# A change to a kernel

A Trainium2 kernel in Tile. Each change is traced through the code before it is run; then its result is given, and at the end why.

## The inputs

From the reference program:

~~~python
D_MODEL = 1024
BATCH = 1
SEQ = 2048
DEPTH = 1
CHUNK = 64
SUB_CHUNK = 16
N_SUB = CHUNK // SUB_CHUNK
N_MEM = 256
M_HEADS = 4
M_DK = 128
M_DV = 128
M_QK = M_HEADS * M_DK
M_WIDTH = M_HEADS * M_DV
CONV_W = 4
G_HEADS = 4
G_DK = 64
G_DV = 128
G_QK = G_HEADS * G_DK
G_WIDTH = G_HEADS * G_DV
G_RANK = 16
G_TAU = 16.0
MIX_WIDTH = M_WIDTH + G_WIDTH
X_HEADS = 4
X_DH = D_MODEL // X_HEADS
D_FF = 4 * D_MODEL
ALPHA = (2.0 * DEPTH) ** 0.25
BETA = (8.0 * DEPTH) ** -0.25
LN_EPS = 1e-5
IN_SIZES = (M_QK, M_QK, M_WIDTH, M_WIDTH, M_HEADS, M_HEADS, G_QK, G_QK, G_WIDTH, G_WIDTH, G_RANK)
IN_COLS = sum(IN_SIZES)
IN_SPLITS = tuple(int(s) for s in np.cumsum(IN_SIZES)[:-1])
kernel_name = "hymba_mlstm_gla_deepnorm_memxattn"
_first_inputs = setup_inputs
_narrow_inputs = setup_inputs
~~~

The reference program's inputs, by name, type and shape:

~~~text
x: float32 [1, 2048, 1024]
mem: float32 [1, 256, 1024]
ln_in_g: float32 [1024]
ln_in_b: float32 [1024]
w_in: float32 [1, 1024, 3608]
conv_w: float32 [1, 4, 1024]
conv_b: float32 [1, 1024]
m_i_bias: float32 [1, 4]
m_f_bias: float32 [1, 4]
m_norm_g: float32 [1, 512]
g_lr_w: float32 [1, 16, 256]
g_lr_b: float32 [1, 256]
g_norm_g: float32 [1, 512]
w_out: float32 [1, 1024, 1024]
ln1_g: float32 [1, 1024]
ln1_b: float32 [1, 1024]
x_wq: float32 [1, 1024, 1024]
x_wk: float32 [1, 1024, 1024]
x_wv: float32 [1, 1024, 1024]
x_wo: float32 [1, 1024, 1024]
ln2_g: float32 [1, 1024]
ln2_b: float32 [1, 1024]
w_ff1: float32 [1, 1024, 4096]
w_ff2: float32 [1, 4096, 1024]
ln3_g: float32 [1, 1024]
ln3_b: float32 [1, 1024]
~~~

## The kernel

This version passes the check below. Parts that the changes do not touch are left out, as marked.

~~~python
from contextlib import ExitStack
import numpy as np
import concourse.bass as bass
from concourse import bass_isa, mybir
from concourse._compat import with_exitstack
from concourse.masks import make_identity
F32 = mybir.dt.float32
F16 = mybir.dt.float16
I32 = mybir.dt.int32
U8 = mybir.dt.uint8
AF = mybir.ActivationFunctionType
ALU = mybir.AluOpType
AX = mybir.AxisListType
P = 128
T = 2048
D = 1024
KC = D // P
NT = T // P
TB = 512
# ... lines 20 to 51 left out
def layer_kernel(ctx: ExitStack, tc, a, out):
# ... lines 53 to 55 left out
    sm = ctx.enter_context(tc.tile_pool(name="sm", bufs=3))
    wst = ctx.enter_context(tc.tile_pool(name="wst", bufs=1))
# ... lines 58 to 73 left out
    h0_d = [dram.tile([P, D], F32, name=f"h0_d{i}") for i in range(NT)]
    ah2_d = [dram.tile([P, D], F32, name=f"ah2_d{i}") for i in range(NT)]
    y_d = [dram.tile([CPB, P, 8, 2, P], F16, name=f"y_d{b}") for b in range(NB)]
    h2_d = [dram.tile([P, 7, D], F16, name=f"h2_d{i}") for i in range(NT // 2)]
    w1_d = [dram.tile([4, P, 2048], F16, name=f"w1_d{j}") for j in range(NJ)]
    w2_d = [dram.tile([2, P, 2048], F16, name=f"w2_d{j}") for j in range(NJ)]
# ... lines 80 to 82 left out
    wqk_d = [dram.tile([2, P, 2048], F16, name=f"wqk_d{h}") for h in range(4)]
    vo_d = [dram.tile([2, P, 2048], F16, name=f"vo_d{h}") for h in range(4)]
    def pow2(mx, name, k=1, bufs=4, pool=None, bits=14):
        pool = pool or sm
        e = sm.tile([P, k], I32, name="p2e")
        n = sm.tile([P, k], I32, name="p2n")
        s = pool.tile([P, k], I32, name=f"{name}_s", bufs=bufs)
        v = pool.tile([P, k], I32, name=f"{name}_i", bufs=bufs)
        nc.vector.tensor_scalar(e, mx.bitcast(I32), EXP_FIELD, None, ALU.bitwise_and)
        nc.vector.tensor_scalar(n, e, float(64 << 23), -1.0, ALU.max, ALU.mult)
        nc.vector.tensor_scalar(s, n, float((254 + bits) << 23), None, ALU.add)
        nc.vector.tensor_scalar(v, e, float(64 << 23), float(bits << 23), ALU.max, ALU.subtract)
        return s.bitcast(F32), v.bitcast(F32)
# ... lines 96 to 107 left out
    def all_max(mx):
        r = sm.tile([P, 1], F32, name="amx")
        nc.gpsimd.partition_all_reduce(r, mx, P, bass_isa.ReduceOp.absmax)
        return r
# ... lines 112 to 118 left out
    def split_with(stg, s, hi, lo, pool=False):
        if pool:
            nc.scalar.activation(stg, stg, AF.Copy, scale=s)
            nc.scalar.copy(hi, stg)
            nc.gpsimd.tensor_tensor(lo, stg, hi, ALU.subtract)
        else:
            nc.scalar.activation(hi, stg, AF.Copy, scale=s)
            nc.vector.scalar_tensor_tensor(lo, stg, s, hi, ALU.mult, ALU.subtract)
    def w_pair(pool=None):
        pool = pool or wsp
        return pool.tile([P, 2048], F16, name="whi"), pool.tile([P, 2048], F16, name="wlo")
    def prep(src, inv_other=None, pool=False, stg=None, pair=None):
        stg = load_stage(src, stg)
        mx = sm.tile([P, 1], F32, name="wmx")
        hi, lo = pair or w_pair()
        absmax(mx, stg)
        s, v = pow2(all_max(mx), "w", bufs=10)
        split_with(stg, s, hi, lo, pool)
# ... lines 137 to 140 left out
        return hi, lo, v
# ... lines 142 to 147 left out
    def gb_load(pool, g, b, name):
        gt = pool.tile([P, D], F32, name=f"g_{name}")
        bt = pool.tile([P, D], F32, name=f"b_{name}")
# ... lines 151 to 153 left out
    def ln_scale(gt, bt, name, bits=14):
# ... lines 155 to 159 left out
        s, inv = pow2(bd, name, bufs=1, pool=const, bits=bits)
        nc.scalar.activation(gt, gt, AF.Copy, scale=s)
        nc.scalar.activation(bt, bt, AF.Copy, scale=s)
# ... lines 163 to 165 left out
    def layer_norm(x, gt, bt, spread=False):
        st = sm.tile([P, 2, 6], F32, name="st")
        mv = sm.tile([P, 2], F32, name="mv")
        rs = sm.tile([P, 2], F32, name="rs")
        for i in range(2):
            nc.vector.bn_stats(st[:, i, :], x[:, i * 512:(i + 1) * 512])
        nc.vector.bn_aggr(mv, st.rearrange("p a b -> p (a b)"))
        nc.vector.tensor_scalar(rs[:, 0:1], mv[:, 1:2], EPS, None, ALU.add)
        nc.gpsimd.tensor_tensor(rs[:, 1:2], rs[:, 0:1], mhalf[:, 0:1], ALU.pow)
        if spread:
            nm = sm.tile([P, 1], F32, name="amx")
            nc.vector.scalar_tensor_tensor(nm, mv[:, 0:1], -1.0, rs[:, 1:2], ALU.mult, ALU.mult)
            nc.scalar.activation(x, x, AF.Identity, scale=rs[:, 1:2], bias=nm)
# ... lines 179 to 181 left out
        nc.vector.scalar_tensor_tensor(x, x, mv[:, 0:1], gt, ALU.subtract, ALU.mult)
        nc.vector.scalar_tensor_tensor(x, x, rs[:, 1:2], bt, ALU.mult, ALU.add)
    def hilo(x, hs, scale):
        nc.scalar.activation(hs[:, 0], x, AF.Copy, scale=scale)
        nc.vector.scalar_tensor_tensor(hs[:, 1], x, scale, hs[:, 0], ALU.mult, ALU.subtract)
# ... lines 187 to 195 left out
    with ExitStack() as actx:
# ... lines 197 to 199 left out
        hT = [slab([P, CPB, 2, KC, P], F16) for b in range(2)]
        pxctx, p1ctx = ExitStack(), ExitStack()
        px = pxctx.enter_context(tc.tile_pool(name="px", bufs=1, reuse_waits="tile", side="right"))
        p1 = p1ctx.enter_context(tc.tile_pool(name="p1", bufs=1, reuse_waits="tile", side="right"))
        est = slab([P, 2, 2048], F32)
        ew = slab([P, 4, 2048], F16)
        gt, bt = gb_load(p1, a["ln_in_g"], a["ln_in_b"], "in")
        inv_h0, ai_h0 = ln_scale(gt, bt, "h0")
        def ln_in(i):
            x = p1.tile([P, D], F32, name="x", bufs=NX)
            nc.sync.dma_start(x, a["x"][i * P:(i + 1) * P, :])
            layer_norm(x, gt, bt)
            b, ii = divmod(i, CPB)
            hs = p1.tile([P, 2, D], F16, name="hs", bufs=NHS)
            hilo1(x, hs, nc.vector)
            to_T(hT[b][:, ii].rearrange("p s k t -> p (s k) t"), hs.rearrange("p s d -> p (s d)"))
# ... lines 216 to 218 left out
        wg_h = p1.tile([P, KC, 48], F16, name="wg_h")
        wg_l = p1.tile([P, KC, 48], F16, name="wg_l")
        gmx = sm.tile([P, 1], F32, name="wmx")
        absmax(gmx, wg)
        s_wg, v_wg = pow2(all_max(gmx), "wg", bufs=1, pool=const)
# ... lines 224 to 240 left out
        s_ym, inv_ym = pow2(bm2, "ym", bufs=1, pool=const)
        def gates(b):
# ... lines 243 to 246 left out
            nc.scalar.activation(gs, pg[0:48, :], AF.Copy, scale=inv_g[0:48])
# ... lines 248 to 252 left out
        def inproj_fm(b, w, n0, dst, scale):
            pq = ps_mm()
            hi, lo = (t.rearrange("p (k n) -> p k n", k=KC) for t in w)
            mm3(pq, [(hi[:, k, n0:n0 + P], lo[:, k, n0:n0 + P], hT[b][:, :, 0, k, :], hT[b][:, :, 1, k, :])
                     for k in range(KC)])
            nc.scalar.activation(dst, pq, AF.Copy, scale=scale)
        def inproj_tm(b, w, cb):
            hi, lo = (t.rearrange("p (k n) -> p k n", k=KC) for t in w)
            for u in range(2):
                pv = ps_mm()
                for v in range(2):
                    i = u * 2 + v
                    mm3(pv[:, v * 256:(v + 1) * 256],
                        [(hT[b][:, i, 0, k, :], hT[b][:, i, 1, k, :], hi[:, k, :], lo[:, k, :]) for k in range(KC)])
# ... lines 267 to 273 left out
        def m_inproj(h, b, w):
            (qh, ql, qv), (vh, vl, vv) = w
            qk = []
            for j in range(2):
# ... lines 278 to 291 left out
                qk.append(cv)
# ... lines 293 to 295 left out
            def cb(u, pv):
                nc.scalar.activation(v1[:, u * 2:u * 2 + 2, 0:P], pv[:, :, 0:P], AF.Copy, scale=vv)
                nc.scalar.activation(sg[:, u * 2:u * 2 + 2, :], pv[:, :, P:2 * P], AF.Sigmoid, scale=vv)
# ... lines 299 to 302 left out
        def gate_math():
# ... lines 304 to 312 left out
            nc.scalar.activation(y, y, AF.Exp, scale=-1.0)
# ... lines 314 to 393 left out
        def m_rec(h, b, blk, u):
# ... lines 395 to 417 left out
            st = sm.tile([P, CPB, 6], F32, name="mst", bufs=2)
            mv = sm.tile([P, CPB, 2], F32, name="mmv")
            for c in range(CPB):
                nc.vector.bn_stats(st[:, c], num[:, c, 0:P])
                nc.vector.bn_aggr(mv[:, c], st[:, c])
# ... lines 423 to 426 left out
            t1 = sm.tile([P, CPB], F32, name="mt1")
            nc.vector.tensor_tensor(t1, r, r, ALU.mult)
            nc.vector.tensor_tensor(t1, t1, mv[:, :, 1], ALU.mult)
            nc.vector.tensor_scalar(t1, t1, EPS, None, ALU.add)
            t2 = sm.tile([P, CPB], F32, name="mt2")
            nc.gpsimd.tensor_tensor(t2, t1, mhalf[:, 0:CPB], ALU.pow)
            nc.vector.scalar_tensor_tensor(t2, t2, s_ym, r, ALU.mult, ALU.mult)
            y = rk[0].tile([P, CPB, P], F32, name="y", bufs=1)
            for c in range(CPB):
                nc.vector.tensor_scalar(y[:, c], num[:, c, 0:P], mv[:, c, 0:1], t2[:, c:c + 1], ALU.subtract, ALU.mult)
            nc.vector.tensor_tensor(y, y, sg, ALU.mult)
            y_out(h, b, y)
        def y_out(h, b, y):
            yh = rk[0].tile([P, CPB, 2, P], F16, name="yh")
# ... lines 441 to 470 left out
        def g_inproj(p, b, w):
# ... lines 472 to 482 left out
            def cbv(u, pv):
                for j in range(2):
                    nc.scalar.activation(vs[j][:, u * 2:u * 2 + 2, :], pv[:, :, j * P:(j + 1) * P], AF.Copy, scale=vv)
            def cbg(u, pv):
                for j in range(2):
                    nc.scalar.activation(zg[j][:, u * 2:u * 2 + 2, :], pv[:, :, j * P:(j + 1) * P], AF.Silu, scale=gv)
# ... lines 489 to 499 left out
            s_t, i_t = pow2(bd, "gy", k=CPB)
# ... lines 501 to 503 left out
        def g_gate(u):
# ... lines 505 to 510 left out
            t1 = p2.tile([P, TB], F32, name="t1")
            bc = p2.tile([P, TB], F32, name="bc", bufs=2)
            nc.vector.tensor_scalar(t1, pz, G["glb"][:, p:p + 1], 0.0, ALU.add, ALU.min)
            nc.scalar.activation(bc, pz, AF.Abs, bias=G["glb"][:, p:p + 1])
            nc.scalar.activation(bc, bc, AF.Exp, scale=-1.0)
            nc.scalar.activation(bc, bc, AF.Ln, bias=1.0)
            nc.gpsimd.tensor_tensor(t1, t1, bc, ALU.subtract)
            for c in range(CPB):
                cs = slice(c * P, (c + 1) * P)
                nc.vector.tensor_tensor_scan(bc[:, cs], G["one"], t1[:, cs], 0.0, ALU.mult, ALU.add)
            bcs[u] = bc
        def g_rec(p, b, blk, u):
# ... lines 523 to 526 left out
            for li_, m in enumerate(LEVELS):
# ... lines 528 to 536 left out
                nc.scalar.activation(x, x, AF.Exp, scale=0.0625)
                nc.vector.tensor_tensor(x4[:, :, 1], x4[:, :, 1], q4[:, :, 1], ALU.mult)
                nc.gpsimd.tensor_tensor(x4[:, :, 0], x4[:, :, 0], k4[:, :, 0], ALU.mult)
                xh = p2.tile([P, TB], F16, name="lxh", bufs=3)
                xl = p2.tile([P, TB], F16, name="lxl", bufs=3)
# ... lines 542 to 564 left out
            nc.scalar.activation(e0, bc, AF.Exp, scale=0.0625)
# ... lines 566 to 572 left out
            nc.scalar.activation(kg, kg, AF.Exp, scale=0.0625)
# ... lines 574 to 626 left out
        def x_mem():
# ... lines 628 to 630 left out
            s, v = pow2(all_max(mx), "mem", bufs=1, pool=const)
            hi = px.tile([P, 2048], F16, name="mem_h")
            lo = px.tile([P, 2048], F16, name="mem_l")
            split_with(stg, s, hi, lo)
            xm["v"] = (hi.rearrange("p (k n) -> p k n", k=KC), lo.rearrange("p (k n) -> p k n", k=KC), v)
# ... lines 636 to 648 left out
        def x_a(n):
            h, side = divmod(n, 2)
            mh, ml, mv = xm["v"]
# ... lines 652 to 658 left out
            nc.scalar.activation(kf, pk, AF.Copy, scale=w1[2])
            mx = sm.tile([P, 1], F32, name="kmx")
            absmax(mx, kf)
            s, v = pow2(all_max(mx), "kf")
            kh = px.tile([P, 2, 256], F16, name="kh")
            kl = px.tile([P, 2, 256], F16, name="kl")
# ... lines 665 to 668 left out
        def x_b(n):
# ... lines 670 to 673 left out
            if wo_:
                hi, lo = (wo_.tile([P, 2048], F16, name=f"xo{j}", bufs=1) for j in range(2))
            else:
                hi, lo = w_pair()
            for u in range(4):
# ... lines 679 to 690 left out
                nc.scalar.activation(hi[:, us], pw, AF.Copy, scale=float(2.0 ** -23))
                nc.vector.scalar_tensor_tensor(lo[:, us], pw, float(2.0 ** -23), hi[:, us], ALU.mult, ALU.subtract)
            dst = wqk_d[h] if side == 0 else vo_d[h]
            nc.sync.dma_start(dst[0], hi)
            nc.sync.dma_start(dst[1], lo)
        def b_out_weights(bw):
# ... lines 697 to 701 left out
            mx1 = sm.tile([P, 1], F32, name="wmx")
            nc.vector.tensor_tensor(mx1, mx[:, 0:1], mx[:, 1:2], ALU.max)
            s_wo, v_wo = pow2(all_max(mx1), "wo", bufs=1, pool=const)
            for i in (1, 0, 2, 3):
                if i != 1:
                    stg = load_stage(a["w_out"][i])
                hi = bw.tile([P, 2, D], F16, name=f"wo_h{i}")
                lo = bw.tile([P, 2, D], F16, name=f"wo_l{i}")
                s = s_wo
                if i >= 2:
                    mx1 = sm.tile([P, 1], F32, name="wmx")
                    absmax(mx1, stg)
                    s, v = pow2(all_max(mx1), f"wo{i}", bufs=1, pool=const)
                    nc.vector.tensor_scalar(inv_y[:, i - 2], inv_y[:, i - 2], v, None, ALU.mult)
                split_with(stg, s, hi.rearrange("p a b -> p (a b)"), lo.rearrange("p a b -> p (a b)"))
                wo[2 * i] = (hi[:, 0], lo[:, 0])
                wo[2 * i + 1] = (hi[:, 1], lo[:, 1])
# ... lines 719 to 723 left out
        def b_x_weights():
            out = []
            for src, k in ((wqk_d, KC), (vo_d, 2)):
                dst = []
                for h2 in range(2):
                    t = slab([P, 2, 2, k, 2048 // k], F16)
                    for hh in range(2):
                        for s_ in range(2):
                            nc.sync.dma_start(t[:, hh, s_], src[h2 * 2 + hh][s_].rearrange("p (k n) -> p k n", k=k))
                        dst.append([t[:, hh, 0], t[:, hh, 1]])
                out.append(dst)
            return out
        rs_, es_ = {}, {}
        def s1(i, pool):
            yt = wsp.tile([P, 8, 2, P], F16, name="whi")
            to_T(yt.rearrange("p f s t -> p (f s) t"), y_d[i // CPB][i % CPB].rearrange("p f s t -> p (f s t)"))
            r = rr.tile([P, D], F32, name="r") if i % 6 < 2 else pool.tile([P, D], F32, name="r", bufs=4)
            nc.gpsimd.dma_start(r, h0_d[i])
            nc.scalar.activation(r, r, AF.Copy, scale=ai_h0)
# ... lines 743 to 749 left out
            hs = wsp.tile([P, 2, D], F16, name="whi")
            hilo1(r, hs, nc.vector)
            h1T = wsp.tile([P, 2, KC * P], F16, name="wlo")
            to_T(h1T.rearrange("p s (k t) -> p (s k) t", t=P), hs.rearrange("p s d -> p (s d)"))
            nc.scalar.activation(r, r, AF.Copy, scale=ai_h1)
# ... lines 755 to 792 left out
        hT += [slab([P, CPB, 2, KC, P], F16) for b in (2, 3)]
# ... lines 794 to 811 left out
        for u in range(len(units)):
# ... lines 813 to 829 left out
            if nx < 8:
                x_a(nx)
                xa.append(nx)
# ... lines 833 to 835 left out
            if units[u] == ("g", 1, NB - 1):
                gla.close()
                rr = ctx.enter_context(tc.tile_pool(name="rr", bufs=2, reuse_waits="tile", side="right"))
                bw = b2ctx.enter_context(tc.tile_pool(name="bw", bufs=1, reuse_waits="tile", side="right"))
# ... lines 840 to 843 left out
    with ExitStack() as bctx:
# ... lines 845 to 857 left out
        def s2(i):
# ... lines 859 to 863 left out
            for u in range(2):
# ... lines 865 to 874 left out
                for v in range(2):
                    h = u * 2 + v
                    nc.scalar.activation(e[:, h], pp[:, v * 256:(v + 1) * 256], AF.Exp, scale=c4[:, h:h + 1],
# ... lines 878 to 881 left out
            hs = bx.tile([P, 2, D], F16, name="hs2")
            for h in range(4):
                hilo(e[:, h], hs[:, :, h * NMEM:(h + 1) * NMEM], r4[:, h:h + 1])
            pT = bx.tile([P, 2, KC * P], F16, name="pT")
            to_T(pT.rearrange("p s (k t) -> p (s k) t", t=P), hs.rearrange("p s d -> p (s d)"))
            es_[i] = pT
        def s3(i):
# ... lines 889 to 901 left out
            t1, t2, t3, t4 = (fm[:, k * 512:(k + 1) * 512] for k in range(4))
            a0, a1, c0, c1_ = r0[:, 0:512], r0[:, 512:D], r1[:, 0:512], r1[:, 512:D]
            nc.gpsimd.tensor_tensor(t1, c0, a0, ALU.subtract)
            nc.gpsimd.tensor_tensor(t3, c1_, c0, ALU.subtract)
            nc.vector.tensor_tensor(t2, c1_, t1, ALU.subtract)
            nc.vector.tensor_tensor(t4, a1, t2, ALU.subtract)
            for k, src in ((0, r0), (2, c1_), (3, fm[:, 0:D]), (5, fm[:, D:2 * D])):
                n = src.shape[-1] // 512
                hs = bx.tile([P, 2, 2, 512], F16, name="hs3", bufs=2)[:, 0:n]
# ... lines 911 to 914 left out
            for ii, rr in ((i - 1, r0), (i, r1)):
                nc.scalar.activation(rr, rr, AF.Copy, scale=ai_h2)
                nc.gpsimd.dma_start(ah2_d[ii], rr)
        even = [None]
        c1ctx = ExitStack()
        forms, acc = {}, [None] * NT
        ORDER = (0, 4, 5, 3, 1, 2, 6)
        def c_form(t, half, f):
            for p in range(4):
                to_T(t[:, p].rearrange("p s k t -> p (s k) t"), h2_d[half * 4 + p][:, f])
            forms[half, f] = t
        def form_tile(pool, name):
            return pool.tile([P, 4, 2, 4, P], F16, name=name)
        def form_stage(t):
            return t.bitcast(F16).rearrange("p (i s k t) -> p i s k t", i=4, s=2, k=4)
        wv = inv_y.rearrange("p a b -> p (a b)")
        w1t, w2t, stgs, us = {}, {}, [None, None], []
# ... lines 932 to 942 left out
        def w1_tasks(j, stg):
# ... lines 944 to 948 left out
            def bound():
                q["m"] = sm.tile([P, 1], F32, name="wmx")
                sq_bound(q["m"], stg, sh)
            def scale():
                q["s"], v = pow2r(all_max(q["m"]), "w", bufs=10, bits=12)
                nc.vector.tensor_tensor(wv[:, j:j + 1], v, inv_h2, ALU.mult)
            def split_a():
                split_with(stg[:, 0:D], q["s"], ah[:, 0:D], al[:, 0:D])
            def split_b():
                split_with(a22, q["s"], ah[:, D:D + 512], al[:, D:D + 512])
                for d, t in ((2, ah), (3, al)):
                    nc.sync.dma_start(w1_d[j][d][:, 0:1536], t[:, 0:1536])
            def sums_a():
                nc.gpsimd.tensor_tensor(a22, a21, a22, ALU.add)
                nc.gpsimd.tensor_tensor(a21, a11, a21, ALU.subtract)
            def sums_b():
                nc.gpsimd.tensor_tensor(a11, a22, a11, ALU.subtract)
                nc.gpsimd.tensor_tensor(a12, a12, a11, ALU.subtract)
            def split_s():
                nc.scalar.activation(sh, stg, AF.Copy, scale=q["s"])
            def split_l(n):
                ns = slice(n * D, (n + 1) * D)
                nc.vector.scalar_tensor_tensor(sl[:, ns], stg[:, ns], q["s"], sh[:, ns], ALU.mult, ALU.subtract)
                if n == 0:
                    return
                if j + 1 < NJ:
                    w1_load(j + 1)
                for d, t in ((0, sh), (1, sl)):
                    nc.sync.dma_start(w1_d[j][d], t)
            def last():
                split_with(stg, q["s"], sh, sl)
                for d, t in ((0, sh), (1, sl)):
                    nc.sync.dma_start(w1_d[j][d], t)
            return dict(bound=bound, scale=scale, split_a=split_a, split_b=split_b, sums_a=sums_a, sums_b=sums_b,
                        split_s=split_s, split_l=split_l, last=last)
        def w1_load(j):
            nc.sync.dma_start(stgs[0] if j == 0 else stgs[1], a["w_ff"][2 * j])
        def w2_load(j):
            nc.sync.dma_start(stgs[0], a["w_ff"][2 * j + 1])
        def w1_reload(j):
            w1_new(j)
            (sh, sl), (ah, al) = w1t[j]
            for d, t in enumerate((sh, sl, ah[:, 0:1536], al[:, 0:1536])):
                nc.sync.dma_start(t, w1_d[j][d][:, 0:t.shape[-1]])
        def w2_tasks(j):
            stg = stgs[0]
            hi, lo = w2t[j]
            q = {}
            def bound():
                q["m"] = sm.tile([P, 1], F32, name="wmx")
                sq_bound(q["m"], stg, hi)
            def scale():
                q["s"], v = pow2r(all_max(q["m"]), "w", bufs=10)
                nc.vector.tensor_copy(wv[:, NJ + j:NJ + j + 1], v)
            def split():
                split_with(stg, q["s"], hi, lo)
                if j + 1 < NJ:
                    w2_load(j + 1)
                for d, t in ((0, hi), (1, lo)):
                    nc.sync.dma_start(w2_d[j][d], t)
            return dict(bound=bound, scale=scale, split=split)
        def w2_reload(j):
            for d in range(2):
                nc.sync.dma_start(w2t[j][d], w2_d[j][d])
        def ffn1(j, half, extra):
            fs = w1_forms(j)
            def prod(wn, f, odd):
                wh, wl = fs[wn]
                t = forms[half, f]
                bank = ps_o() if odd else ps_mm()
                mm3(bank, [(wh[:, k], wl[:, k], t[:, :, 0, k, :], t[:, :, 1, k, :]) for k in range(4)])
                return bank
            def tasks(k):
                for t in extra.get(k, ()):
                    t()
            c11, u2, u3, c22 = zt
            mx = sm.tile([P, 4], F32, name="zmx")
            def relu2(k):
                nc.scalar.activation(zt[k], zt[k], AF.Relu)
                nc.scalar.activation(zt[k], zt[k], AF.Square, accum_out=mx[:, k:k + 1])
            nc.scalar.copy(c11, prod("A11", 0, 0))
            tasks(0)
            nc.vector.tensor_tensor(u2, prod("S2", 4, 1), c11, ALU.add)
            tasks(1)
            nc.vector.tensor_tensor(u3, prod("S3", 5, 0), u2, ALU.add)
            tasks(2)
            nc.scalar.copy(c22, prod("S1", 3, 1))
            nc.gpsimd.tensor_tensor(u2, u2, c22, ALU.add)
            nc.gpsimd.tensor_tensor(c22, c22, u3, ALU.add)
            tasks(3)
            nc.vector.tensor_tensor(c11, prod("A12", 1, 0), c11, ALU.add)
            relu2(0)
            relu2(3)
            tasks(4)
            nc.vector.tensor_tensor(u2, prod("S4", 2, 1), u2, ALU.add)
            relu2(1)
            tasks(5)
            nc.vector.tensor_tensor(u3, prod("A22", 6, 0), u3, ALU.add)
            relu2(2)
            tasks(6)
            return mx
        def u_tasks(j, mx, u):
            q = {}
# ... lines 1052 to 1064 stand in the diff
            if i == NT:
                b2ctx.close()
                c1 = c1ctx.enter_context(tc.tile_pool(name="c1", bufs=1, reuse_waits="tile", side="right"))
                for f in ORDER[:5]:
                    c_form(form_tile(c1, f"hf{f}"), 0, f)
            if i == 2:
                s2(0)
            if i - 1 < NT:
                s2(i - 1)
            if i == NT:
                za, zb = slab([P, 4096], F32), slab([P, 4096], F32)
                stgs[1] = za[:, 0:2048]
                zt += [za[:, 2048 + k * 512:2560 + k * 512] for k in range(4)]
                for n, f in enumerate(ORDER[5:]):
                    c_form(form_stage(zb[:, n * 2048:(n + 1) * 2048]), 0, f)
                w1_load(1)
            if i == NT + 1:
                mx_0 = ffn1(0, 0, {})
            s3(i - 2)
            if i == NT - 2:
                stgs[0] = wst.tile([P, 2048], F32, name="stg")
                w1_new(0)
                w1_load(0)
                t = w1_tasks(0, stgs[0])
                for k in ("bound", "scale", "split_a", "split_b", "sums_a", "sums_b"):
                    t[k]()
                t["last"]()
    with ExitStack() as cctx:
        cctx.enter_context(c1ctx)
        cc_ = cctx.enter_context(tc.tile_pool(name="cc", bufs=1, reuse_waits="tile"))
# ... lines 1095 to 1109 stand in the diff
            uh, ul, iv = uu
            w2h, w2l = (t.rearrange("p (k n) -> p k n", k=2) for t in w2)
            for n in range(2):
                ns = slice(n * 512, (n + 1) * 512)
                po = ps_s()
                mm3(po, [(uh[:, 2 * f + q, p * P:(p + 1) * P], ul[:, 2 * f + q, p * P:(p + 1) * P], w2h[:, f, ns],
                          w2l[:, f, ns]) for f in range(2)])
# ... lines 1117 to 1132 stand in the diff
                    nc.scalar.activation(x, x, AF.Identity, scale=rs[:, 1:2], bias=nm)
                    nc.gpsimd.tensor_tensor(x, x, g3, ALU.mult)
                    nc.gpsimd.tensor_tensor(x, x, b3_, ALU.add)
                else:
                    nc.vector.scalar_tensor_tensor(x, x, mv[:, 0:1], g3, ALU.subtract, ALU.mult)
                    nc.vector.scalar_tensor_tensor(x, x, rs[:, 1:2], b3_, ALU.mult, ALU.add)
                nc.sync.dma_start(out[ii * P:(ii + 1) * P, :], x)
            return stats, apply
        for ii in range(8):
            c_acc(ii)
        stgs[0] = wst.tile([P, 2048], F32, name="stg")
        w2_load(0)
# ... lines 1145 to 1151 stand in the diff
            t1["bound"]()
            t1["scale"]()
            t1["split_a"]()
            t1["split_b"]()
            t1["sums_a"]()
            t1["sums_b"]()
# ... lines 1158 to 1167 stand in the diff
            slots = None
            for half in range(2):
                for j in range(NJ):
                    if half == 0 and j == 0:
                        continue
                    n += 1
                    ex = {}
                    if half == 0:
                        w2t[j] = [w2s[n % 2][:, k] for k in range(2)]
                        t2 = w2_tasks(j)
                        if j + 1 < NJ:
                            w1_new(j + 1)
# ... lines 1180 to 1187 stand in the diff
                            ex = {0: [lambda: c_form(slots[1], 1, ORDER[1]), t2["bound"], t2["scale"]],
                                  1: [t2["split"], lambda: c_form(slots[2], 1, ORDER[2])]}
                            for k in range(3, 7):
                                ex[k - 1] = [lambda k=k: c_form(slots[k], 1, ORDER[k])]
# ... lines 1192 to 1209 stand in the diff
                    if half == 1 and j < NJ - 1 or half == 1:
                        w2_reload(j)
                    ut = u_tasks(j, mx, u)
                    if half == 1 and j >= NJ - 2:
                        for t in ut:
# ... lines 1215 to 1239 stand in the diff
                items = pend
                if k == 0:
                    for kk in (0, 1):
                        for p_ in pend[:2]:
                            ffn2_tile(8 + kk, *p_, kk)
                if k < 2:
                    items = pend[2:]
                for p_ in items:
                    ffn2_tile(8 + k, *p_, k)
                if ln:
                    ln()
                st_, ln = ln3(8 + k, k % 2 == 0)
                st_()
            ln()
def host_arrays(inp):
    def tk(w):
        k, n = w.shape
        return w.reshape(k // P, P, n).transpose(1, 0, 2).reshape(P, -1)
    x = inp["x"][0]
    w_in = inp["w_in"][0]
    mixb = []
    for h in range(4):
        c = slice(h * P, (h + 1) * P)
        mixb.append(tk(np.concatenate([w_in[:, 0:512][:, c], w_in[:, 512:1024][:, c]], 1)))
        mixb.append(tk(np.concatenate([w_in[:, 1024:1536][:, c], w_in[:, 1536:2048][:, c]], 1)))
    for p in range(2):
        c = slice(p * P, (p + 1) * P)
        c2 = slice(p * 256, (p + 1) * 256)
        mixb.append(tk(np.concatenate([w_in[:, 2056:2312][:, c], w_in[:, 2312:2568][:, c]], 1)))
        mixb.append(tk(w_in[:, 2568:3080][:, c2]))
        mixb.append(tk(w_in[:, 3080:3592][:, c2]))
    wgate = tk(np.concatenate([w_in[:, 2048:2056], np.zeros((D, 24), w_in.dtype), w_in[:, 3592:3608]], 1))
    wx = []
    for h in range(4):
        c = slice(h * 256, (h + 1) * 256)
        wx += [tk(inp["x_wk"][0][:, c]), tk(inp["x_wq"][0][:, c].T), tk(inp["x_wv"][0][:, c]), tk(inp["x_wo"][0][c, :])]
    wff = []
    for j in range(NJ):
        c = slice(j * FB, (j + 1) * FB)
        w1 = tk(inp["w_ff1"][0][:, c]).reshape(P, KC, 2, P).transpose(0, 2, 1, 3).reshape(P, -1)
        wff += [w1, tk(inp["w_ff2"][0][c, :])]
    conv = np.concatenate([inp["conv_w"][0], inp["conv_b"]], 0)
    conv = conv.T.reshape(8, P, 5).transpose(1, 0, 2).reshape(P, 40)
    cneg = np.where(np.arange(P)[:, None] <= np.arange(P)[None, :], 0.0, -1e30).astype(np.float32)
    arr = dict(
        x=x, memT=tk(inp["mem"][0].T), w_mix=np.stack(mixb), w_gate=wgate,
        gate_b=np.stack([np.repeat(inp["m_i_bias"][0], 16), np.repeat(inp["m_f_bias"][0], 16)], 1),
        conv=conv, m_norm_g=inp["m_norm_g"][0], g_norm_g=inp["g_norm_g"][0],
        g_lr_w=inp["g_lr_w"][0], g_lr_b=inp["g_lr_b"][0].reshape(2, P).T,
        w_out=np.stack([tk(inp["w_out"][0][i * 256:(i + 1) * 256]) for i in range(4)]),
        w_x=np.stack(wx), w_ff=np.stack(wff),
        ln_in_g=inp["ln_in_g"], ln_in_b=inp["ln_in_b"],
        ln1_g=inp["ln1_g"][0], ln1_b=inp["ln1_b"][0], ln2_g=inp["ln2_g"][0], ln2_b=inp["ln2_b"][0],
        ln3_g=inp["ln3_g"][0], ln3_b=inp["ln3_b"][0],
        lmask=level_masks(), cneg=cneg,
    )
    return {k: np.ascontiguousarray(v) for k, v in arr.items()}
def kernel(**inputs):
    import concourse.bacc as bacc
    import concourse.tile as tile
    from concourse.bass_utils import run_bass_kernel_spmd
    inp = {k: np.asarray(v) for k, v in inputs.items()}
    nc = bacc.Bacc("TRN2", target_bir_lowering=False, num_devices=1)
    arr = host_arrays(inp)
    feeds, aps = {}, {}
    for k, v in arr.items():
        feeds[f"in_{k}"] = v
        aps[k] = nc.dram_tensor(f"in_{k}", v.shape, mybir.dt.from_np(v.dtype), kind="ExternalInput").ap()
    out = nc.dram_tensor("out_0", (T, D), F32, kind="ExternalOutput").ap()
    with tile.TileContext(nc) as tc:
        layer_kernel(tc, aps, out)
    r = run_bass_kernel_spmd(nc, [feeds], core_ids=[0])
    return np.asarray(r.results[0]["out_0"]).reshape(1, T, D)
~~~

## The check

Each version is built for the chip and then run in the instruction-level simulator with its race detector on. The run must end, and the outputs must be finite and agree with the reference within bounds. A version can fail by a data race, a semaphore race, a deadlock, NaN or inf, wrong values, a read of memory that it has not written, or a refusal by the build. The simulator fills memory that was never written with NaN and refuses most reads of bytes that still belong to an earlier tile. Tile gives a tile its slot at its first write; tiles of one tag take their slots in the order in which the code first writes them, while other ready work may be reordered; a deadlock over slots is found when the kernel is built. The race detector takes semaphore waits and drains, with what follows from them, as order. Queue order serves between TensorE's matmuls and transposes, except in the row-tile case below; on another engine it does not order a compute instruction's write after an earlier compute instruction's read, whatever the distance. It also counts as data races, when nothing orders them, two engines on one PSUM bank and 32-partition quadrant, reads included; two matmuls from different row tiles of one tiling mode into one bank and quadrant; and two Pool instructions in which different Q7 cores both read or both write the same 16 partitions, the cores being counted from each operand's start partition. A wait on an engine's compute instruction covers its earlier compute instructions. Most reads of SBUF or PSUM bytes last written under another tensor's name are refused, padding included.

## Change 1, to the kernel above

~~~diff
--- before.py
+++ after.py
@@ -1052,13 +1052,14 @@
             def scale():
                 mx1 = sm.tile([P, 1], F32, name="umx")
                 nc.vector.tensor_reduce(mx1, mx, axis=AX.X, op=ALU.max)
-                q["s"], v = pow2(all_max(mx1), "u")
+                q["s"], q["v"] = pow2(all_max(mx1), "u")
+            def scale_v():
                 iv1 = wv[:, j:j + 1]
-                nc.vector.tensor_scalar(u[2], v, iv1, iv1, ALU.mult, ALU.mult)
+                nc.vector.tensor_scalar(u[2], q["v"], iv1, iv1, ALU.mult, ALU.mult)
                 nc.vector.tensor_tensor(u[2], u[2], wv[:, NJ + j:NJ + j + 1], ALU.mult)
             def split(k):
                 split_with(zt[k], q["s"], u[0][:, k], u[1][:, k])
-            return [scale] + [lambda k=k: split(k) for k in range(4)]
+            return [scale] + [lambda k=k: split(k) for k in range(4)] + [scale_v]
         for i in range(2, NT + 2):
             if i < NT:
                 s1(i, bx)
@@ -1095,15 +1096,18 @@
         accs = []
         for n in range(2):
             t = slab([P, 4, D], F32)
+            if n == 0:
+                pool3 = [t[:, 2 * k:2 * k + 2].rearrange("p a b -> p (a b)") for k in range(2)]
             accs += [t[:, i] for i in range(4)]
         accs += [rr.tile([P, D], F32, name="r") for k in range(2)]
         ua, ub = (cc_.tile([P, 2, 4, TB], F16, name=f"u{k}") for k in "ab")
         w2s = [cc_.tile([P, 2, 2048], F16, name=f"w2{k}") for k in range(2)]
         spare = form_tile(cc_, "hs")
+        pool3 = [a_.bitcast(F16) for a_ in pool3]
         uiv = [sm.tile([P, 1], F32, name=f"uiv{k}", bufs=1) for k in range(3)]
         ubuf = [(t[:, 0], t[:, 1], iv) for t, iv in zip((ua, ub), uiv)]
         def c_acc(ii):
-            acc[ii] = accs[ii % len(accs)]
+            acc[ii] = accs[ii % 8]
             nc.sync.dma_start(acc[ii], ah2_d[ii])
         def ffn2_tile(ii, uu, w2, k):
             p, q = divmod(ii % 8, 2)
@@ -1117,16 +1121,21 @@
                 nc.vector.scalar_tensor_tensor(acc[ii][:, ns], po, iv, acc[ii][:, ns], ALU.mult, ALU.add)
         def ln3(ii, spread):
             x = acc[ii]
-            st = sm.tile([P, 2, 6], F32, name="st")
-            mv = sm.tile([P, 2], F32, name="mv")
-            rs = sm.tile([P, 2], F32, name="rs")
+            st, mv, rs = [], [], []
             def stats():
+                st.append(sm.tile([P, 2, 6], F32, name="st"))
+                mv.append(sm.tile([P, 2], F32, name="mv"))
+                rs.append(sm.tile([P, 2], F32, name="rs"))
+                body(st[0], mv[0], rs[0])
+            def body(st, mv, rs):
                 for i in range(2):
                     nc.vector.bn_stats(st[:, i, :], x[:, i * 512:(i + 1) * 512])
                 nc.vector.bn_aggr(mv, st.rearrange("p a b -> p (a b)"))
                 nc.vector.tensor_scalar(rs[:, 0:1], mv[:, 1:2], EPS, None, ALU.add)
                 nc.gpsimd.tensor_tensor(rs[:, 1:2], rs[:, 0:1], mhalf[:, 0:1], ALU.pow)
             def apply():
+                finish(mv[0], rs[0])
+            def finish(mv, rs):
                 if spread:
                     nm = sm.tile([P, 1], F32, name="amx")
                     nc.vector.scalar_tensor_tensor(nm, mv[:, 0:1], -1.0, rs[:, 1:2], ALU.mult, ALU.mult)
@@ -1145,7 +1154,7 @@
         g3, b3_ = gb_load(cc_, a["ln3_g"], a["ln3_b"], "3")
         with tc.manual_schedule():
             w2t[0] = [w2s[0][:, k] for k in range(2)]
-            t2 = w2_tasks(0)
+            t20 = w2_tasks(0)
             u0 = u_tasks(0, mx_0, ubuf[0])
             w1_new(1)
             t1 = w1_tasks(1, stgs[1])
@@ -1158,10 +1167,7 @@
             t1["split_s"]()
             t1["split_l"](0)
             t1["split_l"](1)
-            t2["bound"]()
-            t2["scale"]()
-            t2["split"]()
-            for t in u0:
+            for t in u0[:5]:
                 t()
             pend = [(ubuf[0], w2t[0])]
             n = 0
@@ -1180,8 +1186,11 @@
                             t1 = w1_tasks(j + 1, stgs[1])
                             t1["bound"]()
                             t1["scale"]()
-                            ex = {0: [t2["bound"], t1["split_a"]], 1: [t1["split_b"], t1["sums_a"], t2["scale"]],
-                                  2: [t1["sums_b"], t2["split"]], 4: [t1["split_s"]]}
+                            ta = t20 if j == 1 else t2
+                            ex = {0: [ta["bound"], t1["split_a"]], 1: [t1["split_b"], t1["sums_a"], ta["scale"]],
+                                  2: [t1["sums_b"], ta["split"]], 4: [t1["split_s"]]}
+                            if j == 1:
+                                ex[3] = [u0[5]]
                         else:
                             w1_reload(0)
                             slots = [spare, form_stage(stgs[1])] + [forms[0, f] for f in ORDER]
@@ -1192,18 +1201,22 @@
                     else:
                         w2t[j] = [w2s[n % 2][:, k] for k in range(2)]
                         if j == NJ - 1:
-                            w2t[j] = [forms[0, ORDER[6]].rearrange("p i s k t -> p (i s k t)")[:, k * 2048:(k + 1) * 2048]
+                            w2t[j] = [pool3[0][:, k * 2048:(k + 1) * 2048]
                                       for k in range(2)]
                         if j + 1 < NJ:
                             w1_reload(j + 1)
+                        if 1 <= j <= 4:
+                            (sa, la), (sb, lb) = old[2 * j - 2:2 * j]
+                            ex = {0: [sa], 1: [la], 3: [sb], 4: [lb]}
                     u = ubuf[n % 2]
                     if half == 1 and j == NJ - 1:
-                        uc = forms[0, ORDER[5]].rearrange("p i s k t -> p (i s k t)").rearrange(
-                            "p (s k t) -> p s k t", s=2, k=4)
+                        uc = pool3[1].rearrange("p (s k t) -> p s k t", s=2, k=4)
                         u = (uc[:, 0], uc[:, 1], uiv[2])
                     e2 = {}
                     if half == 0 and j + 1 < NJ:
                         e2 = {0: [lambda: t1["split_l"](0)], 1: [lambda: t1["split_l"](1)]}
+                        if j == 1:
+                            e2.update({4: [t2["bound"]], 5: [t2["scale"]], 6: [t2["split"]]})
                     mx = ffn1(j, half, ex)
                     if half == 0 and j == NJ - 4:
                         c_form(spare, 1, ORDER[0])
@@ -1215,25 +1228,24 @@
                             t()
                         pend.append((u, w2t[j]))
                         continue
-                    lo, ln = (0 if half == 0 or j == 0 else 8), None
+                    lo = 0 if half == 0 or j == 0 else 8
                     for k in range(8):
                         ffn2_tile(lo + k, *pend[0], k)
-                        if half == 1 and j == 0:
-                            if ln:
-                                ln()
-                                if k - 1 + 10 < 16:
-                                    c_acc(k - 1 + 10)
-                            st_, ln = ln3(k, k % 4 != 0)
-                            st_()
                         for t in e2.get(k, ()):
                             t()
                         if 2 <= k and ut:
                             ut.pop(0)()
-                    if ln:
-                        ln()
+                    for t in ut:
+                        t()
                     if half == 0 and j == NJ - 1:
-                        for ii in (8, 9):
+                        accs[:] = [*accs[8:10]]
+                        for f in ORDER[4:]:
+                            t = forms[0, f].rearrange("p i s k t -> p (i s k t)").bitcast(F32)
+                            accs += [t[:, 0:D], t[:, D:2 * D]]
+                        for ii in range(8, 16):
                             c_acc(ii)
+                    if half == 1 and j == 0:
+                        old = [ln3(k, False) for k in range(8)]
                     pend = [(u, w2t[j])]
             ln = None
             for k in range(8):
~~~

### Trace

1. Hunks in order.
- `u_tasks`: `scale` keeps `q["v"]`, and the new `scale_v` writes `u[2]`. It goes last of six tasks.
- Accumulators: `pool3` names two F16 views of the first slab, and `c_acc` indexes `ii % 8`.
- `ln3`: the `st`, `mv`, `rs` tiles are created inside `stats`.
- Prologue: `t20` replaces `t2` and its three calls move later; only `u0[:5]` runs.
- `half == 0` tasks: at `j == 1` the first three calls come from `t20`, and `u0[5]` goes to `ex[3]`.
- `half == 1` tasks: `old` norms of rows 0 to 7 run in `j` 1 to 4. The last w2 and u go to `pool3`. At half 0, `j == 1`, `e2` also takes `t2`.
- ffn2 loop: the norm and `c_acc` calls leave it. At the end of half 0 `accs` is rebuilt from the two `rr` tiles and `forms[0, f]` for `ORDER[4:]`, and rows 8 to 15 are loaded.

2. Is `iv` ready before ffn2 reads it? `t20["scale"]` writes `wv[:, NJ]` in `tasks(1)` of `ffn1(1, 0)`. `u0[5]` reads it in `tasks(3)`. The first `ffn2_tile` on `pend[0]` follows that call. For `j = 1`, `ut` holds six tasks popped at k = 2 to 7, so `scale_v` runs at k = 7, after `e2[5]` has run `t2["scale"]` for `wv[:, NJ+1]`. At k = 7 `e2` runs before the pop too. For `j = 2` to 7, `ex` has written `wv[:, NJ+j]` already. `q["v"]` comes from a tag of 4 buffers named `u`, and no other `u` scale runs before `u0[5]`. This closes.

3. Does the w2 staging keep its order? `stgs[0]` holds block 0. `t20["split"]` runs in `tasks(2)` at `j = 1` and then calls `w2_load(1)`. `t2` of `j = 1` binds, scales and splits in `e2` 4, 5 and 6, then loads block 2, which `j = 2` binds in `tasks(0)`. Targets: block 0 in `w2s[0]`, block 1 with n = 1 in `w2s[1]`. ffn2 at `j = 1` reads `w2s[0]` only, while `e2` fills `w2s[1]`. This closes.

4. Rows 0 to 7: `accs[0]` to `accs[7]` are the two slabs. At half 1, `j == 0`, `lo = 0` finishes those rows with the last half-0 block, and `old` is created afterwards. `j = 1` takes `old[0:2]`, and `j = 4` takes `old[6:8]`. Each pair runs stats, apply, stats, apply, so one set of `st`/`mv`/`rs` is live at a time. The tiles are allocated at the calls, which fits three buffers.

5. `pool3[0]` is rows 0 and 1 of the first slab, 2048 F32, or 4096 F16: two views of 2048. `pool3[1]` is rows 2 and 3, rearranged to s=2, k=4, t=512. They are written at `j = NJ - 1`, after `j = 4` has stored those rows. The views keep the slab's name. This closes.

6. Now the rebuilt `accs`. Its length: two `rr` tiles plus three forms times two halves, which is 8. `ii` 8 to 15 map to indices 0 to 7. A form is 4·2·4·128 = 4096 F16, which is 2048 F32, so `t[:, 0:D]` and `t[:, D:2 * D]` fit in shape.

7. Who still owns those three forms? `ORDER = (0, 4, 5, 3, 1, 2, 6)`, so `ORDER[4:]` is forms 1, 2 and 6 of half 0. At half 0, `j == NJ - 1`, `slots = [spare, form_stage(stgs[1])] + [forms[0, f] for f in ORDER]`. Therefore:
- `slots[2]` = `forms[0, 0]`
- `slots[3]` = `forms[0, 4]`
- `slots[4]` = `forms[0, 5]`
- `slots[5]` = `forms[0, 3]`
- `slots[6]` = `forms[0, 1]`

The fills are `c_form(slots[1], ...)`, `c_form(slots[2], ...)` and `for k in range(3, 7): ex[k - 1] = [lambda k=k: c_form(slots[k], 1, ORDER[k])]`. At k = 6, `ex[5]` places `forms[1, 6]` in the bytes of `forms[0, 1]`. That is legal at that time, since "A12" read form 1 before `tasks(4)`. Only `slots[7]` and `slots[8]`, forms 2 and 6, stay free. The removed lines used exactly those two, `ORDER[5]` and `ORDER[6]`, for the last u and w2.

8. Does the new load overwrite `forms[1, 6]` while it is live? The order within half 0, `j = 7` is: `ffn1(7, 0, ex)` runs `ex[5]` and fills `forms[1, 6]`; the eight ffn2 tiles run; then `c_acc(8)` to `c_acc(15)` run. `c_acc(10)` writes `accs[2]`, the first 1024 F32 of `forms[0, 1]`, and `c_acc(11)` writes the second 1024. All of `forms[1, 6]` is replaced by `ah2_d[10]` and `ah2_d[11]`.

9. Is `forms[1, 6]` read afterwards? In half 1, `j = 0`, `ffn1(0, 1, ex)` reaches `prod("A22", 6, 0)`, whose `t = forms[half, f]` is that view. Nothing refills it: half 1 makes no `c_form` call in the printed lines. So the moving operand of these matmuls is fp32 data read as fp16 pairs. It is read for every `j` of half 1. Moreover, `ffn2_tile` for rows 10 and 11 adds into the same bytes from `j = 1` on.

10. Could the order or the names turn this into another class? The writes are DMAs into views of the same tile, and the reads are of the same tile. Tile tracks RAW and WAR over them, so each matmul waits for the loads: no race follows, and the bytes are written under the tile's own name. The build has legal shapes and dtypes.

11. Finite or not? `ah2_d` holds `rr` scaled by `ai_h2`, in ordinary fp32. The upper half of a word near 1 reads as a finite fp16. The lower half is mantissa bits, near random, and fp16 has inf or NaN when its five exponent bits are all ones, about 1 in 32. Each contraction over 128 partitions, with 4 blocks of k, meets several such values in nearly every column. A product with such a value would be inf or NaN, and inf against mixed signs gives NaN. `nc.vector.tensor_tensor(u3, prod("A22", 6, 0), u3, ALU.add)` would pass it into `zt[2]`.

12. Other rows: `accs[4:8]` lie in forms 2 and 6 of half 0, which no half-1 slot holds. Half 0 is over by then, so those close. The `rr` rows 8 and 9 are separate tiles.

13. Weighing. The scheduling moves of steps 2 to 5 hold. The certain fault is the overlap of `forms[1, 6]` with rows 10 and 11, met first at "A22" of half 1, `j = 0`, on every schedule. The low halves of fp32 words give fp16 inf and NaN, so non-finite values should appear before any comparison of finite wrong ones. The forecast is NaN or inf, with wrong values as the second possibility.

Verdict before the run: it produces NaN or inf (chance of passing: 3 in 100).

### Result

The version produced NaN or inf.

~~~text
NonfiniteError: hf1_16228 has 980 nan elements, 1.495361328125%
~~~

## Trying a fix

Steps 7 to 9 found it: `hf1` is `forms[0, 1]`, from which "A22" reads 128 × 512 = 65536 elements; 980 are NaN. `ORDER[4:]` is the slip. Two rows need another home: `stgs[0]` holds 2048 F32 and is idle after `t2["split"]` of block 7.

~~~diff
--- before.py
+++ after.py
@@ -1239,6 +1239,6 @@
                         t()
                     if half == 0 and j == NJ - 1:
-                        accs[:] = [*accs[8:10]]
-                        for f in ORDER[4:]:
+                        accs[:] = [*accs[8:10], stgs[0][:, 0:D], stgs[0][:, D:2 * D]]
+                        for f in ORDER[5:]:
                             t = forms[0, f].rearrange("p i s k t -> p (i s k t)").bitcast(F32)
                             accs += [t[:, 0:D], t[:, D:2 * D]]
~~~

Rows 10 and 11 move to `stgs[0]`, and rows 12 to 15 to forms 2 and 6 of half 0, so `forms[1, 6]` survives. The list still has 2 + 2 + 4 = 8 entries and no tile is added. In half 1 `w2_reload` bypasses `stgs[0]`, and the loads wait for the last split. The remaining risk is a use of that tile in the left-out `w1_new`, or a second fault in the moved norms; both look unlikely. Chance of passing: 88 in 100.

The patched version passed the check.

The patched version passed in the simulator and was not run on a chip. It cures the fault: no accumulator row lies in `hf1` any more. The cause's "of block 7" is false: `D_FF` 4096 in blocks of 256 columns gives 16 blocks, so the last `t2["split"]` is that of block 15. Its 65536 elements are one moving operand `t[:, :, s, k, :]`; "A22" as a whole reads that many for each of four `k` and two `s`. The forecast's doubt about the left-out `w1_new` did not come true. The patch keeps all of the change's moves.

## Why change 1 failed

The deciding rule comes from the code: bytes still to be read as a form may not become an accumulator. Before the change, rows 8 to 15 were loaded only into slab and `rr` tiles, so the same slots were safe. A chip would be harmed too: the overwrite is in the program (not run).

The trace in hindsight. The forecast was right, by the real cause. Steps 7 to 9 decided it: slot 6, the two row loads and the later "A22" read.

In step 2 the range "For `j = 2` to 7" stops too early, and step 8's "`ffn1(7, 0, ex)`" is false. `reshape(P, KC, 2, P)` makes a block 256 columns wide, so the last `j` is 15.

Step 5, "after `j = 4` has stored those rows", is loose: `old[0:2]` and `old[2:4]` store rows 0 to 3 in `j` 1 and 2. The order it needs holds.

Step 11, "in nearly every column", is false. Low halves sit in alternate columns, so 256 of 512 meet them; the high half of a moderate fp32 value is finite. Its 1 in 32 of the low halves stands: about 1 in 64 of all elements, or 1024 of 65536, near the count reported.

The result settles the doubt between non-finite and finite wrong values. No second fault showed once the patched version ran.

To carry over. When a change gives dead buffers a new use, list every slot assignment that still holds live data at that point, here the `slots` list against `ORDER[4:]`, and follow each overlap to its next read.
